# A change to a kernel

A Trainium2 kernel in raw Bass. Each change is traced through the code before it is run; then its result is given, and at the end why.

## The inputs

From the reference program:

~~~python
D_MODEL = 1024
BATCH = 1
SEQ = 512
DEPTH = 1
RET_HEADS = 4
RET_DK = 128
RET_DV = 256
RET_CHUNK = 128
DIFF_HEADS = 4
DIFF_DK = 128
DIFF_DV = 256
Q_BLOCK = 128
ROPE_THETA = 10000.0
N_GROUPS = 4
EXPERTS_PER_GROUP = 8
N_EXPERTS = 32
TOP_K = 2
D_EXPERT = 512
MOE_BLOCK = 128
EPS = 1e-6
RET_QK = 512
RET_V = 1024
DIFF_QK = 1024
DIFF_V = 1024
IN_OFFSETS = (512, 1024, 2048, 3072, 4096, 5120, 6144, 7168)
D_IN = 8192
CHUNK = 64
D_MIX = D_MODEL
ATTN_HEADS = 8
ATTN_KV_HEADS = 2
HEAD_DIM = 64
ATTN_GROUP = ATTN_HEADS // ATTN_KV_HEADS
WINDOW = 128
WIN_CHUNKS = WINDOW // CHUNK
BAND = (WIN_CHUNKS + 1) * CHUNK
D_ATTN = ATTN_HEADS * HEAD_DIM
D_KV = ATTN_KV_HEADS * HEAD_DIM
POOL_WINDOWS = (2, 4, 8, 16)
POOL_GROUPS = len(POOL_WINDOWS)
D_POOL = D_MIX - D_ATTN
POOL_GROUP_DIM = D_POOL // POOL_GROUPS
D_IN_2 = D_ATTN + 2 * D_KV + D_POOL
REL_BUCKETS = 32
REL_MAX_DIST = 128
PEER_KEYS = 128
PEER_EXPERTS = PEER_KEYS * PEER_KEYS
PEER_HEADS = 8
PEER_TOPK = 16
def setup_inputs(seed=0):
    out = dict(first_inputs(seed))
    for name, value in second_inputs(seed + 1).items():
        if name != "x":
            out[name + "_2"] = value
    return out
def setup_inputs(seed=0):
    import zlib
    import numpy as np
    out = dict(_drawn_inputs(seed))
    spreads = {}
    factors = {'lam_q1': 3.571,
     'lam_k1': 4.196,
     'lam_q2': 3.612,
     'lam_k2': 2.946,
     'diff_norm': 4.716,
     'b_router_group': 16.313,
     'b_router_expert': 4.253,
     'norm_final': 2.711,
     'norm1_g_2': 4.753,
     'q_norm_g_2': 8.0,
     'k_norm_g_2': 8.0,
     'attn_sinks_2': 8.0,
     'pool_scale_2': 14.675,
     'norm2_g_2': 64.0,
     'rel_bias_2': 4.399}
    for name, (base, spread) in spreads.items():
        noise = np.random.default_rng([zlib.crc32(name.encode()), seed]).standard_normal(out[name].shape)
        drawn = base * np.exp(spread * noise) if base else spread * noise
        out[name] = __import__('jax').numpy.asarray(drawn.astype(out[name].dtype))
    for name, factor in factors.items():
        out[name] = (out[name] * factor).astype(out[name].dtype)
    return out
~~~

## The kernel

This version passes the check below. Parts that the changes do not touch are left out, as marked.

~~~python
from contextlib import ExitStack
from dataclasses import dataclass
import concourse.bass as bass
from concourse import mybir
F32 = mybir.dt.float32
F32R = mybir.dt.float32r
I32 = mybir.dt.int32
U32 = mybir.dt.uint32
BF16 = mybir.dt.bfloat16
ACT = mybir.ActivationFunctionType
ALU = mybir.AluOpType
AX = mybir.AxisListType
P = 128
T = 512
TT = T // P
D = 1024
DC = D // P
# ... lines 18 to 23 left out
EXPERTS = 32
# ... lines 25 to 27 left out
SMALL = 64
PAIRS = 8
WHOLE = EXPERTS - 2 * PAIRS
TWICE = 3
C_AGAIN = WHOLE + PAIRS
# ... lines 33 to 48 left out
S_MOE = 22
# ... lines 50 to 59 left out
        self.sem, self.n = sem, 0
# ... lines 61 to 71 left out
    for slot in range(2):
# ... lines 73 to 89 left out
def pool_low(m, pool, s, slot, quarters=range(4)):
# ... lines 91 to 95 left out
def three_passes(pe, out, w, x, start, stop):
    pe.matmul(out, w[0], x[0], start=start, stop=False)
    pe.matmul(out, w[0], x[1], start=False, stop=False)
    return pe.matmul(out, w[1], x[0], start=False, stop=stop)
# ... lines 100 to 104 left out
def stage_mixer(nc, m):
# ... lines 106 to 111 left out
    units = [(h, t) for h in range(HEADS) for t in ORDER]
# ... lines 113 to 115 left out
    with ExitStack() as own:
        sb = lambda name, shape, dt=F32: own.enter_context(nc.sbuf_tensor("mx_" + name, shape, dt))
# ... lines 118 to 120 left out
        m.high, m.low = sb("slab_high", [P, 1, SLAB], F32R), sb("slab_low", [P, 1, SLAB], F32R)
# ... lines 122 to 127 left out
            ro = do = [beneath.enter_context(nc.sbuf_tensor(f"mx_o_{v}", [P, DC, T], F32R)) for v in ("high", "low")]
# ... lines 129 to 145 left out
        at = SWA_HEADS * VEC
# ... lines 147 to 158 left out
        gate = scratch[:, 4:6, :]
# ... lines 160 to 181 left out
            m.sem(f"ret_{v}") for v in ("turned", "valued", "scores", "weighted", "out", "squared", "total", "root", "normed"))
        lam_ready, lam_exp, ada_used, gated, gate_used, ro_final, ro_high, ro_low, merged_by = (
# ... lines 184 to 186 left out
            m.sem(f"diff_{v}") for v in ("turned", "valued", "scores", "maxed", "exped", "mixed", "swapped", "swapped_sb",
                                         "out", "squared", "total", "root", "normed"))
# ... lines 189 to 669 left out
        def _(dve):
# ... lines 671 to 726 left out
            def r_norm(i):
                dve.wait_ge(r_root, i + 1)
                chain(dve.reciprocal(r_std, r_std))
                for c in range(2):
                    last = dve.tensor_tensor(roT[:, 2 * i + c, :], r_bank[i % 2][c][:, :], r_std, ALU.mult)
# ... lines 732 to 740 left out
            def d_norm(i):
                dve.wait_ge(d_root, i + 1)
                chain(dve.reciprocal(d_std, d_std))
                for c in range(2):
                    last = dve.scalar_tensor_tensor(out=turned_out[:, c, :], in0=m.bank[c][:, :],
# ... lines 746 to 897 left out
def stage_route(nc, m, xT, hT, scale, shift):
    E = EXPERTS
    with ExitStack() as own:
        sb = lambda name, shape, dt=F32: own.enter_context(nc.sbuf_tensor("rt_" + name, shape, dt))
# ... lines 902 to 916 left out
        both = sb("both", [P, TT, E])
# ... lines 918 to 938 left out
        rows = sb("rows", [P, 2, D])
        root, spread_ready, spread, scaled, shifted, gx_ready, gx_done, hot_ready, ranked, placed, table, turned, rows_ready, cleared, named = (
# ... lines 941 to 954 left out
        def _(pool):
# ... lines 956 to 960 left out
            columns = moe_units()[2]
# ... lines 962 to 996 left out
        def _(act):
            act.activation(col_std[:, :], m.bank[4][:, 36 * TT:37 * TT], ACT.Sqrt, bias=m.eps[:, :], scale=1.0 / D).then_inc(root, 1)
            half = SLAB // 2
            for h in range(2):
                act.wait_ge(m.half_loaded[h], 16 + 16 * S_MOE)
                act.activation(m.high[:, 0, h * half:(h + 1) * half], m.half_slab[:, h, :], ACT.Copy).then_inc(m.highs, 2)
# ... lines 1003 to 1005 left out
            for t in range(TT):
                if t >= 2:
                    act.wait_ge(rows_out[t % 2], 16 * (t // 2))
                for i in range(2):
                    act.wait_ge(turned, 2 * t + i + 1)
                    act.activation(rows[:, t % 2, i * 512:(i + 1) * 512], m.bank[2 * (t % 2) + i][:, :], ACT.Copy).then_inc(rows_ready, 1)
# ... lines 1012 to 1015 left out
        def _(dve):
# ... lines 1017 to 1023 left out
            def first_low(h):
                dve.wait_ge(m.highs, 4 * S_MOE + 2 * h + 2)
                dve.tensor_tensor(m.low[:, 0, h * half:(h + 1) * half], m.half_slab[:, h, :],
                                  m.high[:, 0, h * half:(h + 1) * half].bitcast(F32), ALU.subtract).then_inc(m.lows, 2)
# ... lines 1028 to 1031 left out
            dve.tensor_tensor(spread_of[:, :, :], bcast(m.ident, 1, TT), bcast(col_std[:, :], 2, P), ALU.mult).then_inc(spread_ready, 1)
# ... lines 1033 to 1043 left out
            for t in range(TT):
                last = dve.tensor_tensor(e_in[:, t, :].rearrange("p (g e) -> p g e", g=GROUPS),
# ... lines 1046 to 1055 left out
            for k in range(2):
                last = dve.tensor_tensor(hot[:, k, :, :], bcast(iota[:, 0:E], 1, TT), bcast(picked[:, k, :], 2, E), ALU.is_equal)
# ... lines 1058 to 1082 left out
            src = over[:, :]
            a = 0
            step = 1
            while step < E:
                dve.tensor_copy(scan[:, a, 0:step], src[:, 0:step])
                chain(dve.tensor_tensor(scan[:, a, step:E], src[:, step:E], src[:, 0:E - step], ALU.add))
                src = scan[:, a, :]
# ... lines 1090 to 1093 left out
            main, again, beyond, lane = (blocks_of[:, i, :] for i in range(4))
# ... lines 1095 to 1159 left out
def moe_units():
    wholes = [0, 4, 1, 5, 2, 6, 3, 7] + list(range(8, WHOLE))
    units, places, columns = [], [], []
# ... lines 1163 to 1183 left out
def moe_products(units):
    gate, up, down = {0: 1}, {}, {}
    n = 1
    for u, unit in enumerate(units):
# ... lines 1188 to 1200 left out
    return gate, up, down
def moe_slots(units, gate, up, down):
    over = {}
    for u, unit in enumerate(units):
        for at, number in ((at_gate, gate), (at_up, up), (at_down, down)):
            over[at(unit.job)] = number[u]
    slot, free, held = {}, {}, [0, 0]
    for p in range(3 * EXPERTS):
        slot[p] = held.index(min(held))
        free[p] = held[slot[p]]
        held[slot[p]] = over[p]
    return slot, free
def stage_experts(nc, m):
    F = 512
    E = EXPERTS
    COUNT = 3 * E
    half = SLAB // 2
    units, places, columns = moe_units()
    gate_at, up_at, down_at = moe_products(units)
    slot, free = moe_slots(units, gate_at, up_at, down_at)
    UNITS, XS = len(units), len(columns)
    final = {unit.x: u for u, unit in enumerate(units) if unit.closes}
    opened = {u: unit.x for u, unit in enumerate(units) if unit.opens}
    turned, n = {}, 0
    for u, unit in enumerate(units):
        if unit.kind != "small":
            n += 1
            turned[u] = n
    agains = [u for u, unit in enumerate(units) if unit.kind == "again"]
# ... lines 1230 to 1242 stand in the diff
        d = m.dram
        slab_at = {at(j): (j, w) for j in range(E) for w, at in enumerate((at_gate, at_up, at_down))}
        def raw(p, h):
            if p % 3 == 2:
                return m.spare_slab[:, h * half:(h + 1) * half]
            return m.half_slab[:, 2 * (p % 3) + h, :]
        def wait_raw(engine, p, h):
            if p < 2:
                engine.wait_ge(m.half_loaded[2 * p + h], 16 + (16 * S_MOE if p == 0 else 0))
            else:
# ... lines 1253 to 1266 stand in the diff
            return (m.bank[7], m.bank[0]) if units[u].kind == "again" else (m.bank[2], m.bank[3])
        @block.sync
        def _(sp):
            number = {}
            for p in range(2, COUNT):
                j, w = slab_at[p]
                if j >= 1 and w == 0:
                    number[j] = sp.value_load(m.steer[0:1, places[j]:places[j] + 1], min_val=0, max_val=E - 1)
                for h in range(2):
                    if p >= 3:
                        sp.wait_ge(m.lows, slabs_before(p - 3) + 2 * h + 2)
                    part = slice(h * half, (h + 1) * half)
                    if j == 0:
                        src = m.weights[S_MOE + w][:, part]
                    else:
                        src = m.weights[bass.ds(number[j] * 3 + (S_MOE + w), 1)].rearrange("a p n -> (a p) n")[:, part]
                    sp.dma_start(raw(p, h), src).then_inc(m.moe_loaded[p % 3][h], 16)
        @block.gpsimd
        def _(pool):
            def store(v):
                pool.wait_ge(y_sb, 2 * final[v] + 2)
                pool.indirect_dma_start(
                    out=d.y_rows, out_offset=bass.IndirectOffsetOnAxis(ap=m.pairs[:, columns[v]:columns[v] + 1], axis=0),
                    in_=y[:, v % 2, :], in_offset=None, bounds_check=2 * T - 1, oob_is_err=False).then_inc(y_out[v % 2], 16)
            for v in range(2, XS):
                pool.wait_ge(xt_mm, 2 * (v - 1))
                pool.indirect_dma_start(
                    out=x[:, v % 2, :], out_offset=None, in_=d.h_rows,
                    in_offset=bass.IndirectOffsetOnAxis(ap=m.tokens[:, columns[v]:columns[v] + 1], axis=0),
# ... lines 1296 to 1301 left out
        def _(pe):
            def turn_x(v):
                pe.wait_ge(x_in[v % 2], 16 * (v // 2 + 1))
                if v >= 1:
                    pe.wait_ge(xt_low, 2 * v)
                for k in range(DC):
                    mm = pe.transpose(m.bank[4 + k // 4][:, (k % 4) * P:(k % 4 + 1) * P],
                                      x[:, v % 2, k * P:(k + 1) * P], m.ident)
                    if k % 4 == 3:
# ... lines 1311 to 1343 stand in the diff
                if h == 0:
                    pe.wait_ge(xt_low, 2 * units[u].x + 2)
                    if units[u].kind == "again":
# ... lines 1347 to 1359 stand in the diff
                p = at_down(units[u].job)
                s = slot[p]
                if ks[0] == 0:
                    pe.wait_ge(hidt_low, u + 1)
                    if units[u].kind == "again":
                        pe.wait_ge(gated, u + 2)
                    elif u >= 1:
                        pe.wait_ge(y_sb, 2 * u)
                banks = down_banks(u)
                for k in ks:
# ... lines 1370 to 1384 stand in the diff
            gate_half(0, 1)
            for u in range(UNITS):
                if units[u].kind == "again":
                    continue
                if units[u].kind == "twice":
                    gate_half(u + 1, 0)
                    gate_half(u + 1, 1)
# ... lines 1392 to 1412 left out
        def _(act):
            def highs(p):
                if free[p]:
                    act.wait_ge(done, free[p])
                for h in range(2):
                    wait_raw(act, p, h)
                    act.activation(m.high[:, slot[p], h * half:(h + 1) * half], raw(p, h), ACT.Copy).then_inc(m.highs, 2)
            def turned_of(u):
                if u in opened:
                    v = opened[u]
                    if v >= 2:
# ... lines 1424 to 1447 stand in the diff
                if unit.opens and unit.x >= 2:
                    act.wait_ge(y_out[par], 16 * (unit.x // 2))
# ... lines 1450 to 1457 stand in the diff
            silu(0)
            for u in range(UNITS):
                if units[u].kind == "again":
                    continue
                if units[u].kind == "twice":
                    out(u - 1)
                    silu(u + 1)
# ... lines 1465 to 1467 left out
                    hidden(u)
# ... lines 1469 to 1471 left out
                    hidden(u + 1)
                    out(u)
                else:
# ... lines 1475 to 1480 left out
                    hidden(u)
                    if ahead:
                        silu(u + 1)
                        if units[u + 1].kind == "twice":
                            turned_of(u + 2)
                        highs(at_up(units[u + 1].job))
                        if units[u + 1].kind != "twice":
# ... lines 1488 to 1490 left out
        def _(dve):
            def low(p, h):
                part = slice(h * half, (h + 1) * half)
                dve.wait_ge(m.highs, slabs_before(p) + 2 * h + 2)
                dve.tensor_tensor(m.low[:, slot[p], part], raw(p, h), m.high[:, slot[p], part].bitcast(F32),
                                  ALU.subtract).then_inc(m.lows, 2)
            def turned_of(u):
# ... lines 1498 to 1524 stand in the diff
            low(1, 0)
            low(1, 1)
            for u in range(UNITS):
                if units[u].kind == "again":
                    continue
                if units[u].kind == "twice":
                    low(at_gate(units[u + 2].job), 0)
                    hidden(u)
                    low(at_gate(units[u + 2].job), 1)
                    turned_of(u + 2)
                    hidden(u + 1)
                    low(at_down(units[u].job), 0)
                    hidden_low(u)
                    low(at_down(units[u].job), 1)
                    low(at_up(units[u + 2].job), 0)
                    low(at_up(units[u + 2].job), 1)
                    turned_of(u + 3)
                    hidden_low(u + 1)
                else:
                    ahead = u + 1 < UNITS
# ... lines 1545 to 1552 stand in the diff
                        if units[u + 1].kind == "twice":
                            turned_of(u + 2)
                        low(at_up(units[u + 1].job), 0)
# ... lines 1556 to 1561 stand in the diff
    elif x < 6:
        s, j = S_IN2 + 2, x - 4
    elif x < 10:
        s, j = S_IN2 + 1, x - 6
    else:
        s, j = S_OUT2 + (x - 10) // 4, (x - 10) % 4
    return m.weights[s][:, j * D:(j + 1) * D]
def peer_source(m, g):
    return m.weights[S_WQ + g // 4][:, (g % 4) * D:(g % 4 + 1) * D]
def stage_attend(nc, m, h, final_gain, gain):
    x_high, x_low = h
    H, RING, SLOTS_AHEAD = SWA_HEADS, 4, 8
    K_TILE, V_TILE, POOL_TILE, OUT_TILE, TILES = 4, 5, 6, 10, 18
    units = [(t, half) for t in range(TT) for half in range(2)]
    EARLY = 4
    with ExitStack() as own:
        sb = lambda name, shape, dt=F32: own.enter_context(nc.sbuf_tensor("at_" + name, shape, dt))
# ... lines 1579 to 1581 left out
        high, low = sb("high", [P, SLOTS_AHEAD, D], F32R), sb("low", [P, SLOTS_AHEAD, D], F32R)
# ... lines 1583 to 1592 left out
        rows = [part[:, :, :].rearrange("p a b -> p (a b)").rearrange("p (y d) -> p y d", d=D) for part in (sc, pT, sq, bias)]
# ... lines 1594 to 1616 left out
        block = own.enter_context(nc.Block(no_gpsimd_drain=True))
# ... lines 1618 to 1621 left out
        def _(sp):
            for t in range(TT):
                for i in range(2):
                    first = i * T + t * P
                    sp.dma_start(rows[t][:, i, :], d.y_rows[first:first + P, :]).then_inc(rows_in[t], 16)
# ... lines 1627 to 1638 left out
        def _(pool):
            for x in range(TILES):
                pool.wait_ge(highs, x + 1)
                if x >= SLOTS_AHEAD:
                    pool.wait_ge(done, x - SLOTS_AHEAD + 1)
                pool.tensor_tensor(low[:, x % SLOTS_AHEAD, :], raw[:, x % RING, :], high[:, x % SLOTS_AHEAD, :].bitcast(F32),
                                   ALU.subtract).then_inc(lows, 1)
            pool.wait_ge(turned, len(units))
            for g in range(4):
                pool.wait_ge(m.peer_highs, g + 1)
                pool.tensor_tensor(m.peer_low[:, g, :], raw[:, g, :], m.peer_high[:, g, :].bitcast(F32),
                                   ALU.subtract).then_inc(m.peer_lows, 1)
        @block.tensor
        def _(pe):
            def part(x, bank, ks, first, last):
# ... lines 1654 to 1670 left out
            def turn(u):
# ... lines 1672 to 1679 left out
                mm.then_inc(turned, 1)
# ... lines 1681 to 1701 left out
            def fill(u):
                if u < 4:
# ... lines 1704 to 1707 left out
                    part(POOL_TILE + u, m.bank[7], range(DC), 0, DC - 1).then_inc(done, 1)
# ... lines 1709 to 1751 left out
            for k in range(DC):
                pe.wait_ge(x_lows, k + 1)
                for j in range(4):
                    mm = part(j, m.bank[j], (k,), 0, DC - 1)
                    if k == DC - 1:
                        mm.then_inc(done, 1)
            part(K_TILE, m.bank[6], range(DC), 0, DC - 1).then_inc(done, 1)
            part(V_TILE, m.bank[7], range(DC), 0, DC - 1).then_inc(done, 1)
# ... lines 1760 to 1788 left out
            for j in range(6):
                part(OUT_TILE + j, m.bank[j], range(4), None, 3).then_inc(done, 1)
            for j in (6, 7):
                part(OUT_TILE + j, m.bank[j], range(DC), 0, DC - 1).then_inc(done, 1)
# ... lines 1793 to 1800 left out
        def _(act):
            def split(x):
                act.wait_ge(raw_in[x % RING], 16 * (x // RING + 1))
                if x >= SLOTS_AHEAD:
                    act.wait_ge(done, x - SLOTS_AHEAD + 1)
                act.activation(high[:, x % SLOTS_AHEAD, :], raw[:, x % RING, :], ACT.Copy).then_inc(highs, 1)
# ... lines 1807 to 1905 left out
        def _(dve):
# ... lines 1907 to 1946 left out
            def average(g):
                window = 2 << g
                dve.wait_ge(pool_sb, g + 1)
                src, step, a = poolT[:, g, :], 1, 0
                while step < window:
                    dve.tensor_copy(run[:, a, 0:step], src[:, 0:step])
                    chain(dve.tensor_tensor(run[:, a, step:T], src[:, step:T], src[:, 0:T - step], ALU.add))
                    src = run[:, a, :]
# ... lines 1955 to 2016 left out
            for k in range(DC):
                last = dve.scalar_tensor_tensor(out=m.xT[:, k, :], in0=m.xT[:, k, :], scalar=final_gain[:, k:k + 1],
# ... lines 2019 to 2063 left out
def stage_peer(nc, m, h, xT):
# ... lines 2065 to 2067 left out
    RING, ROWS_AHEAD = 4, 5
# ... lines 2069 to 2091 left out
    with ExitStack() as own:
        sb = lambda name, shape, dt=F32: own.enter_context(nc.sbuf_tensor("pe_" + name, shape, dt))
        raw = m.ring
        high, low = m.peer_high, m.peer_low
# ... lines 2096 to 2119 left out
        rows = sb("rows", [P, ROWS_AHEAD, D])
# ... lines 2121 to 2154 left out
        x_turned, own_out = m.sem("pe_x_turned"), m.sem("pe_own_out")
# ... lines 2156 to 2171 left out
        def _(sp):
            sp.dma_start(subkeys[:, :, :], d.subkeys).then_inc(keys_in, 16)
            for g in range(RING, CHUNKS):
                wait_low(sp, g - RING)
                if g < V0:
                    src = peer_source(m, g)
                else:
                    first = 4 * v_slab((g - V0) // 4) + g % 4
                    src = d.v_rows[first * P:(first + 1) * P, :]
# ... lines 2181 to 2206 left out
        def _(pe):
            def features(g, first, width):
                slot = g % RING
# ... lines 2210 to 2276 left out
            for v in range(N):
                g, n, j = V0 + v, v // 4, v % 4
                slot = g % RING
# ... lines 2280 to 2282 left out
                for i in (3, 4, 5, 0, 1, 2) if v == 0 else range(6):
                    t, half = i // 2, slice(i % 2 * HALF, (i % 2 + 1) * HALF)
                    own = slice(t * P, (t + 1) * P)
# ... lines 2286 to 2301 left out
        def _(act):
# ... lines 2303 to 2358 left out
            for u in range(N):
                g, n, j = U0 + u, u // 4, u % 4
                act.wait_ge(done, g + 1)
# ... lines 2362 to 2388 left out
                for t in range(1, TT):
                    if u == RANK * (t + 1) + LATER:
                        act.wait_ge(turned, t)
                        act.activation(e_turned[:, :, (t - 1) * P:t * P], m.bank[7][:, 0:3 * P].rearrange("p (i q) -> p i q", q=P),
                                       ACT.Copy).then_inc(turned_sb, 1)
# ... lines 2394 to 2412 left out
            act.wait_ge(x_turned, 1)
            for i in range(0, 6, 2):
                act.wait_ge(out_ready, i + 1)
                act.activation(y_dense(i), m.bank[i][:, :], ACT.Copy).then_inc(done_out[0], 1)
        @block.vector
        def _(dve):
            chain = lambda instruction: m.chain(dve, instruction)
            def take(g):
                dve.wait_ge(highs, g + 1)
                dve.tensor_tensor(low[:, g % RING, :], raw[:, g % RING, :], high[:, g % RING, :].bitcast(F32),
                                  ALU.subtract).then_inc(lows_dve, 1)
# ... lines 2424 to 2442 left out
            def second_rank(t, step):
# ... lines 2444 to 2482 left out
                elif step in (6, 7):
# ... lines 2484 to 2493 left out
                    if which == 0 and t >= 2:
                        dve.wait_ge(turned, t - 1)
# ... lines 2496 to 2520 left out
            def dot(k):
                slot = k % ROWS_AHEAD
                dve.wait_ge(row_in[slot], 16 * (k // ROWS_AHEAD + 1))
                dve.tensor_tensor_reduce(out=rows[:, slot, :], in0=rows[:, slot, :], in1=h_row[:, :], scale=1.0, scalar=0.0,
                                         op0=ALU.mult, op1=ALU.add, accum_out=row_act[:, k:k + 1]).then_inc(dots, 1)
            def add_row(k):
                r = N + k
                slot = r % ROWS_AHEAD
                dve.wait_ge(row_in[slot], 16 * (r // ROWS_AHEAD + 1))
                if k < 2:
                    dve.tensor_scalar(sums[:, k, :], rows[:, slot, :], row_coef[:, k:k + 1], None, ALU.mult).then_inc(adds, 1)
# ... lines 2532 to 2550 left out
            for k in range(DC + 2):
# ... lines 2552 to 2554 left out
                if k >= 2:
                    dve.wait_ge(rounded, k - 1)
                    dve.tensor_tensor(low_in[:, k - 2, :], work[:, k - 2, :], high_in[:, k - 2, :].bitcast(F32),
                                      ALU.subtract).then_inc(h_lows, 1)
# ... lines 2559 to 2579 left out
            for v in range(N):
# ... lines 2581 to 2593 left out
                if v == N - 2:
                    dve.wait_ge(x_turned, 1)
# ... lines 2596 to 2601 left out
def over_high(m, act, raw, s, q, highs):
    w = SLAB // 4
    act.activation(m.high[:, s % 2, q * w:(q + 1) * w], raw[:, q * w:(q + 1) * w], ACT.Copy).then_inc(highs, 1)
def over_low(m, dve, raw, s, q, highs, lows):
    w = SLAB // 4
    dve.wait_ge(highs, 4 * s + q + 1)
    dve.tensor_tensor(m.low[:, s % 2, q * w:(q + 1) * w], raw[:, q * w:(q + 1) * w],
                      m.high[:, s % 2, q * w:(q + 1) * w].bitcast(F32), ALU.subtract).then_inc(lows, 1)
def stage_overflow(nc, m):
    F = 512
# ... lines 2612 to 2618 stand in the diff
        raw = [m.half_slab[:, 0:2, :].rearrange("p a n -> p (a n)"), m.half_slab[:, 2:4, :].rearrange("p a n -> p (a n)"),
               m.spare_slab]
        raw_in = [m.sem(f"ov_raw{i}") for i in range(3)]
        x_in, xt_mm, xt_high, xt_low, highs, lows, used, gated, hid_ready, hidt_mm, hidt_high, hidt_low, y_sb, y_out = (
            m.sem(f"ov_{v}") for v in ("x_in", "xt_mm", "xt_high", "xt_low", "highs", "lows", "used", "gated", "hid", "hidt_mm",
                                       "hidt_high", "hidt_low", "y_sb", "y_out"))
        block = own.enter_context(nc.Block(no_gpsimd_drain=True))
# ... lines 2626 to 2632 left out
        def _(sp):
            for x in range(4):
                sp.dma_start(m.ring[:, x, :], attend_source(m, x)).then_inc(m.ring_in[x], 16)
            def body(b):
                e = sp.value_load(m.steer[0:1, EXPERTS + b:EXPERTS + b + 1], min_val=0, max_val=EXPERTS - 1)
                for i in range(3):
                    if b >= 1:
                        sp.wait_ge(lows, 12 * (b - 1) + 4 * i + 4)
                    sp.dma_start(raw[i], m.weights[bass.ds(e * 3 + (S_MOE + i), 1)].rearrange("a p n -> (a p) n")
# ... lines 2642 to 2646 left out
        def _(pool):
            def body(b):
# ... lines 2649 to 2654 left out
                pool.wait_ge(y_sb, 2 * b + 2)
# ... lines 2656 to 2660 left out
            for i in range(2):
                pool.wait_ge(m.moe_y_out[i], 16 * ((len(columns) + 1 - i) // 2))
        @block.tensor
        def _(pe):
            def body(b):
# ... lines 2666 to 2672 left out
                if b >= 1:
                    pe.wait_ge(gated, b)
                    pe.wait_ge(hid_ready, b)
                for i in range(2):
                    s = 3 * b + i
                    for k in range(DC):
# ... lines 2679 to 2682 left out
                        at, cols = slice(k * P, (k + 1) * P), slice(k * F, (k + 1) * F)
# ... lines 2684 to 2686 left out
                pe.wait_ge(hid_ready, b + 1)
                for k in range(4):
                    mm = pe.transpose(m.bank[6][:, k * P:(k + 1) * P], hid[:, k * P:(k + 1) * P], m.ident)
                mm.then_inc(hidt_mm, 1)
                pe.wait_ge(hidt_low, b + 1)
                if b >= 1:
                    pe.wait_ge(y_sb, 2 * b)
                s = 3 * b + 2
                for k in range(4):
                    pe.wait_ge(lows, 4 * s + k + 1)
                    for n in range(2):
                        at, cols = slice(k * P, (k + 1) * P), slice(k * D + n * F, k * D + (n + 1) * F)
# ... lines 2699 to 2703 left out
        def _(act):
# ... lines 2705 to 2711 left out
            def body(b):
                for n in range(2):
# ... lines 2714 to 2716 left out
                    act.activation(x_high[:, n * F:(n + 1) * F], m.bank[4 + n][:, :], ACT.Copy).then_inc(xt_high, 1)
# ... lines 2718 to 2720 left out
                if b >= 1:
                    act.wait_ge(hid_ready, b)
                act.activation(gate[:, :], m.bank[0][:, :], ACT.Silu).then_inc(gated, 1)
                high(b, 2)
                act.wait_ge(hidt_mm, b + 1)
                if b >= 1:
                    act.wait_ge(used, 3 * b)
                act.activation(hid_high[:, :], m.bank[6][:, :], ACT.Copy).then_inc(hidt_high, 1)
# ... lines 2729 to 2731 left out
                for n in range(2):
                    act.activation(y[:, n * F:(n + 1) * F], m.bank[2 + n][:, :], ACT.Copy).then_inc(y_sb, 1)
            each(act, body)
        @block.vector
        def _(dve):
# ... lines 2737 to 2739 left out
            def body(b):
                for n in range(2):
                    dve.wait_ge(xt_high, 2 * b + n + 1)
                    part = slice(n * F, (n + 1) * F)
                    dve.tensor_tensor(x_low[:, part], m.bank[4 + n][:, :], x_high[:, part].bitcast(F32),
                                      ALU.subtract).then_inc(xt_low, 1)
# ... lines 2746 to 2748 left out
                dve.wait_ge(gated, b + 1)
                dve.wait_ge(used, 3 * b + 2)
                if b >= 1:
                    dve.wait_ge(hidt_mm, b)
                dve.tensor_tensor(hid[:, :], gate[:, :], m.bank[1][:, :], ALU.mult).then_inc(hid_ready, 1)
                low(b, 2, (3,))
                dve.wait_ge(hidt_high, b + 1)
                dve.tensor_tensor(hid_low[:, :], m.bank[6][:, :], hid_high[:, :].bitcast(F32), ALU.subtract).then_inc(hidt_low, 1)
# ... lines 2757 to 2760 left out
def program(nc, d):
    with ExitStack() as ctx:
        m = Names()
        m.dram = d
        m.weights = d.weights
        held = lambda name: ctx.enter_context(nc.semaphore(name))
        m.sem = lambda name: nc.alloc_semaphore(name=name)
        keep = lambda name, shape, dt=F32: ctx.enter_context(nc.sbuf_tensor(name, shape, dt))
        m.psum = ctx.enter_context(nc.psum_tensor("psum", [P, 8, 512], F32))
        m.bank = [m.psum[:, i, :] for i in range(8)]
# ... lines 2771 to 2777 left out
        m.ident = m.const[:, C_IDENT:C_IDENT + P]
# ... lines 2779 to 2781 left out
        m.before = m.const[:, C_BEFORE:C_BEFORE + P]
        m.vec = keep("vec", [P, 5, DC])
        m.small = keep("small", [P, 6])
# ... lines 2785 to 2801 left out
        m.ring = keep("ring", [P, 4, D])
        m.run = keep("run", [P, 2, T])
        block_one = ctx.enter_context(ExitStack())
        m.half_slab = block_one.enter_context(nc.sbuf_tensor("half_slab_moe", [P, 4, SLAB // 2], F32))
        hT = block_one.enter_context(nc.sbuf_tensor("hT", [P, DC, T], F32))
        m.moe_y = block_one.enter_context(nc.sbuf_tensor("moe_y", [P, 2, D], F32))
        m.moe_y_out = [m.sem(f"moe_y{i}") for i in range(2)]
        tokens_of = block_one.enter_context(ExitStack())
        m.high, m.low = (tokens_of.enter_context(nc.sbuf_tensor(name, [P, 2, SLAB], F32R)) for name in ("slab_high_moe", "slab_low_moe"))
        m.moe_x = tokens_of.enter_context(nc.sbuf_tensor("moe_x", [P, 2, D], F32))
        m.moe_x_in = [m.sem(f"moe_x{i}") for i in range(2)]
# ... lines 2813 to 2819 stand in the diff
        block_one.close()
        nc.clear_and_free_semaphores(nc.allocated_since(before_stages))
        nc.all_engine_barrier()
        h = [keep("h_high", [P, DC, T], F32R), keep("h_low", [P, DC, T], F32R)]
        with ExitStack() as beneath:
            m.peer_low, m.peer_high = (beneath.enter_context(nc.sbuf_tensor(x, [P, 4, D], F32R)) for x in ("peer_low", "peer_high"))
        stage_attend(nc, m, h, m.vec[:, 2, :], m.vec[:, 3, :])
        stage_peer(nc, m, h, xT)
def kernel(**inputs):
# ... lines 2829 to 2850 left out
    kv = np.zeros((P, SLAB), np.float32)
# ... lines 2852 to 2859 left out
    weights = np.stack(slabs)
    def cols(v):
# ... lines 2862 to 2888 left out
    arrays = {
# ... lines 2890 to 2904 left out
        "small": np.concatenate([np.tile(a["q_norm_g_2"][0], 2)[:, None], np.tile(a["k_norm_g_2"][0], 2)[:, None],
# ... lines 2906 to 2920 left out
    scratch = lambda name, shape, dt=F32: nc.dram_tensor(name, shape, dt, kind="Internal").ap()
# ... lines 2922 to 2933 left out
~~~

## The check

Each version is built for the chip and then run in the instruction-level simulator with its race detector on. The run must end, and the outputs must be finite and agree with the reference within bounds. A version can fail by a data race, a semaphore race, a deadlock, NaN or inf, wrong values, a read of memory that it has not written, or a refusal by the build. The simulator fills memory that was never written with NaN and refuses most reads of bytes that still belong to an earlier tile.

## Change 1, to the kernel above

~~~diff
--- before.py
+++ after.py
@@ -1230,13 +1230,14 @@
     with ExitStack() as own:
         sb = lambda name, shape, dt=F32: own.enter_context(nc.sbuf_tensor("moe_" + name, shape, dt))
         x, x_in = m.moe_x, m.moe_x_in
-        x_high, x_low = m.moe_x_high, m.moe_x_low
+        x_parts = m.moe_x_parts
         gate = sb("gate", [P, 2, F])
         hid = sb("hid", [P, 2, F])
-        hid_high = sb("hid_high", [P, 2, F], F32R)
-        hid_low = sb("hid_low", [P, 2, F], F32R)
+        hid_parts = sb("hid_parts", [P, 2, 4, 2 * P], F32R)
+        fold, folded = sb("fold", [P, SMALL]), m.sem("moe_folded")
+        gate_small, hid_small = sb("gate_small", [P, 2, 4 * SMALL]), sb("hid_small", [P, 2, 4 * SMALL])
+        rows_sb = m.sem("moe_rows_sb")
         y, y_out = m.moe_y, m.moe_y_out
-        zeros, cleared = sb("zeros", [P, 4 * SMALL]), m.sem("moe_cleared")
         done, y_sb, xt_mm, xt_high, xt_low, gated, hid_ready, hidt_mm, hidt_high, hidt_low = (
             m.sem(f"moe_{v}") for v in ("done", "y_sb", "xt_mm", "xt_high", "xt_low", "gated", "hid", "hidt_mm", "hidt_high", "hidt_low"))
         block = own.enter_context(nc.Block(no_gpsimd_drain=True))
@@ -1253,14 +1254,36 @@
                 engine.wait_ge(m.moe_loaded[p % 3][h], 16 * (p // 3 + (1 if p % 3 == 2 else 0)))
         def slabs_before(p):
             return 4 * (S_MOE + p)
+        smalls = [u for u, unit in enumerate(units) if unit.kind == "small"]
+        number_of = {u: i for i, u in enumerate(smalls)}
         def small(u):
             return units[u].kind == "small"
-        def width(u):
-            return 4 * SMALL if small(u) else F
-        def lanes(u):
-            return slice(0, SMALL if small(u) else P)
-        def slots(u):
-            return SMALL if small(u) else P
+        def paired(v):
+            return columns[v] >= WHOLE and columns[v] < C_AGAIN
+        def x_whole(v, k):
+            return [x_parts[:, v % 2, k, 0:P], x_parts[:, v % 2, k, P:2 * P]]
+        def x_small(unit, k):
+            return x_parts[:, unit.x % 2, k, 2 * unit.lane:2 * unit.lane + P]
+        def x_part(v, n, part):
+            tile = x_parts[:, v % 2, 4 * n:4 * n + 4, :]
+            if paired(v):
+                return tile.rearrange("p k (e a t) -> p k e a t", e=2, a=2)[:, :, :, part, :]
+            return tile[:, :, part * P:(part + 1) * P]
+        def x_turned(v, n):
+            if paired(v):
+                return m.bank[4 + n].rearrange("p (k e t) -> p k e t", k=4, e=2)
+            return m.bank[4 + n].rearrange("p (k t) -> p k t", k=4)
+        def hid_whole(u, k):
+            return [hid_parts[:, u % 2, k, 0:P], hid_parts[:, u % 2, k, P:2 * P]]
+        def hid_part(u, part):
+            if small(u):
+                own = part if units[u].lane == 0 else 1 - part
+                return hid_parts[:, u % 2, :, own * SMALL:(own + 1) * SMALL]
+            return hid_parts[:, u % 2, :, part * P:(part + 1) * P]
+        def hid_source(u):
+            if small(u):
+                return hid_small[:, u % 2, :].rearrange("p (k t) -> p k t", k=4)
+            return m.bank[6].rearrange("p (k t) -> p k t", k=4)
         def gate_bank(u):
             return m.bank[7 if units[u].kind == "again" else 0]
         def down_banks(u):
@@ -1311,33 +1334,36 @@
                         mm.then_inc(xt_mm, 1)
             def turn_hid(u):
                 if small(u):
+                    fold_rows(u)
                     return
                 pe.wait_ge(hid_ready, u + 1)
                 for k in range(4):
                     mm = pe.transpose(m.bank[6][:, k * P:(k + 1) * P], hid[:, u % 2, k * P:(k + 1) * P], m.ident)
                 mm.then_inc(hidt_mm, 1)
-            def into_hidden_turned(unit, s, bank, h):
-                par = unit.x % 2
-                if h == 0:
-                    pe.matmul(bank[:, 0:4 * SMALL], zeros[:, 0:P].bitcast(F32R), zeros[:, :].bitcast(F32R), start=True, stop=False)
-                for k in range(4 * h, 4 * h + 4):
-                    at = slice(k * P + unit.lane, k * P + unit.lane + SMALL)
-                    for f in range(4):
-                        cols = slice(k * F + f * P, k * F + (f + 1) * P)
-                        mm = three_passes(pe, bank[:, f * SMALL:(f + 1) * SMALL], [m.high[:, s, cols], m.low[:, s, cols]],
-                                          [x_high[:, par, at], x_low[:, par, at]], False, k == DC - 1 and f == 3)
-                return mm
+            def fold_rows(u):
+                if u >= 1:
+                    if small(u - 1):
+                        pe.wait_ge(hid_ready, u)
+                    else:
+                        pe.wait_ge(hidt_low, u)
+                i = number_of[u]
+                for part, rows in enumerate((gate, hid)):
+                    pe.wait_ge(rows_sb, 2 * i + part + 1)
+                    for k in range(4):
+                        mm = pe.matmul(m.bank[6][:, (4 * part + k) * SMALL:(4 * part + k + 1) * SMALL],
+                                       rows[:, u % 2, k * P:(k + 1) * P], fold[:, :], start=True, stop=True)
+                mm.then_inc(folded, 1)
             def into_hidden(u, p, bank, h):
                 unit = units[u]
-                par, s = unit.x % 2, slot[p]
+                s = slot[p]
                 pe.wait_ge(m.lows, slabs_before(p) + 2 * h + 2)
-                if small(u):
-                    mm = into_hidden_turned(unit, s, bank, h)
-                else:
-                    for k in range(4 * h, 4 * h + 4):
-                        at, cols = slice(k * P, (k + 1) * P), slice(k * F, (k + 1) * F)
-                        mm = three_passes(pe, bank[:, :], [x_high[:, par, at], x_low[:, par, at]],
-                                          [m.high[:, s, cols], m.low[:, s, cols]], k == 0, k == DC - 1)
+                for k in range(4 * h, 4 * h + 4):
+                    cols = slice(k * F, (k + 1) * F)
+                    weights = [m.high[:, s, cols], m.low[:, s, cols]]
+                    if small(u):
+                        mm = two_passes(pe, bank[:, :], x_small(unit, k), weights, k == 0, k == DC - 1)
+                    else:
+                        mm = three_passes(pe, bank[:, :], x_whole(unit.x, k), weights, k == 0, k == DC - 1)
                 if h == 1:
                     mm.then_inc(done, 1)
             def gate_half(u, h):
@@ -1347,13 +1373,19 @@
                         if agains.index(u) >= 1:
                             pe.wait_ge(y_sb, 2 * agains[agains.index(u) - 1] + 2)
                     elif u >= 1:
-                        pe.wait_ge(gated, u)
+                        if small(u - 1):
+                            pe.wait_ge(rows_sb, 2 * number_of[u - 1] + 1)
+                        else:
+                            pe.wait_ge(gated, u)
                         if u - 2 in agains:
                             pe.wait_ge(y_sb, 2 * (u - 2) + 2)
                 into_hidden(u, at_gate(units[u].job), gate_bank(u), h)
             def up(u):
                 if u >= 1:
-                    pe.wait_ge(hid_ready, u)
+                    if small(u - 1):
+                        pe.wait_ge(rows_sb, 2 * number_of[u - 1] + 2)
+                    else:
+                        pe.wait_ge(hid_ready, u)
                 for h in range(2):
                     into_hidden(u, at_up(units[u].job), m.bank[1], h)
             def down(u, ks=range(4)):
@@ -1370,15 +1402,20 @@
                     if k % 2 == 0:
                         pe.wait_ge(m.lows, slabs_before(p) + k + 2)
                     for n in range(2):
-                        at, cols = slice(k * slots(u), (k + 1) * slots(u)), slice(k * D + n * F, k * D + (n + 1) * F)
-                        mm = three_passes(pe, banks[n][lanes(u), :], [hid_high[:, u % 2, at], hid_low[:, u % 2, at]],
-                                          [m.high[:, s, cols], m.low[:, s, cols]], k == 0, k == 3)
+                        cols = slice(k * D + n * F, k * D + (n + 1) * F)
+                        weights = [m.high[:, s, cols], m.low[:, s, cols]]
+                        if small(u):
+                            own = units[u].lane
+                            hids = [hid_parts[:, u % 2, k, own:own + SMALL], hid_parts[:, u % 2, k, SMALL - own:2 * SMALL - own]]
+                            mm = three_passes(pe, banks[n][0:SMALL, :], hids, weights, k == 0, k == 3)
+                        else:
+                            mm = three_passes(pe, banks[n][:, :], hid_whole(u, k), weights, k == 0, k == 3)
                 if ks[-1] == 3:
                     mm.then_inc(done, 1)
             def turn_x_of(u):
                 if u in opened:
                     turn_x(opened[u])
-            pe.wait_ge(cleared, 1)
+            pe.wait_ge(folded, 1)
             turn_x(0)
             gate_half(0, 0)
             turn_x(1)
@@ -1424,24 +1461,38 @@
                         act.wait_ge(done, up_at[final[v - 2]])
                     for n in range(2):
                         act.wait_ge(xt_mm, 2 * v + n + 1)
-                        act.activation(x_high[:, v % 2, n * F:(n + 1) * F], m.bank[4 + n][:, :], ACT.Copy).then_inc(xt_high, 1)
+                        act.activation(x_part(v, n, 0), x_turned(v, n), ACT.Copy).then_inc(xt_high, 1)
             def silu(u):
                 act.wait_ge(done, gate_at[u])
                 if u >= 2:
-                    act.wait_ge(hid_ready, u - 1)
-                w = width(u)
-                act.activation(gate[:, u % 2, 0:w], gate_bank(u)[:, 0:w], ACT.Silu).then_inc(gated, 1)
+                    if small(u - 2):
+                        act.wait_ge(folded, 2 + number_of[u - 2])
+                    else:
+                        act.wait_ge(hid_ready, u - 1)
+                if small(u):
+                    act.activation(gate[:, u % 2, :], gate_bank(u)[:, :], ACT.Copy).then_inc(rows_sb, 1)
+                else:
+                    act.activation(gate[:, u % 2, :], gate_bank(u)[:, :], ACT.Silu).then_inc(gated, 1)
+            def folded_silu(u):
+                if small(u):
+                    i = number_of[u]
+                    act.wait_ge(done, up_at[u])
+                    if u >= 2 and not small(u - 2):
+                        act.wait_ge(hidt_mm, turned[u - 2])
+                    act.activation(hid[:, u % 2, :], m.bank[1][:, :], ACT.Copy).then_inc(rows_sb, 1)
+                    act.wait_ge(folded, 2 + i)
+                    if u >= 2 and small(u - 2):
+                        act.wait_ge(hid_ready, u - 1)
+                    act.activation(gate_small[:, u % 2, :], m.bank[6][:, 0:4 * SMALL], ACT.Silu).then_inc(gated, 1)
             def hidden(u):
+                folded_silu(u)
+                if small(u):
+                    act.wait_ge(hid_ready, u + 1)
+                else:
+                    act.wait_ge(hidt_mm, turned[u])
                 if u >= 2:
                     act.wait_ge(done, down_at[u - 2])
-                w = width(u)
-                if small(u):
-                    act.wait_ge(hid_ready, u + 1)
-                    src = hid[:, u % 2, 0:w]
-                else:
-                    act.wait_ge(hidt_mm, turned[u])
-                    src = m.bank[6][:, :]
-                act.activation(hid_high[:, u % 2, 0:w], src, ACT.Copy).then_inc(hidt_high, 1)
+                act.activation(hid_part(u, 0), hid_source(u), ACT.Copy).then_inc(hidt_high, 1)
             def out(u):
                 unit = units[u]
                 par = unit.x % 2
@@ -1450,8 +1501,11 @@
                 act.wait_ge(done, down_at[u])
                 banks = down_banks(u)
                 for n in range(2):
-                    act.activation(y[unit.lane:unit.lane + slots(u), par, n * F:(n + 1) * F], banks[n][lanes(u), :],
-                                   ACT.Copy).then_inc(y_sb, 1)
+                    if small(u):
+                        act.activation(y[unit.lane:unit.lane + SMALL, par, n * F:(n + 1) * F], banks[n][0:SMALL, :],
+                                       ACT.Copy).then_inc(y_sb, 1)
+                    else:
+                        act.activation(y[:, par, n * F:(n + 1) * F], banks[n][:, :], ACT.Copy).then_inc(y_sb, 1)
             turned_of(0)
             turned_of(1)
             highs(1)
@@ -1498,27 +1552,30 @@
                 if u in opened:
                     v = opened[u]
                     for n in range(2):
-                        part = slice(n * F, (n + 1) * F)
                         dve.wait_ge(xt_high, 2 * v + n + 1)
-                        dve.tensor_tensor(x_low[:, v % 2, part], m.bank[4 + n][:, :], x_high[:, v % 2, part].bitcast(F32),
+                        dve.tensor_tensor(x_part(v, n, 1), x_turned(v, n), x_part(v, n, 0).bitcast(F32),
                                           ALU.subtract).then_inc(xt_low, 1)
             def hidden(u):
                 dve.wait_ge(gated, u + 1)
+                if small(u):
+                    i = number_of[u]
+                    dve.wait_ge(folded, 2 + i)
+                    if u >= 2 and small(u - 2):
+                        dve.wait_ge(hidt_high, u - 1)
+                    dve.tensor_tensor(hid_small[:, u % 2, :], gate_small[:, u % 2, :], m.bank[6][:, 4 * SMALL:8 * SMALL],
+                                      ALU.mult).then_inc(hid_ready, 1)
+                    return
                 dve.wait_ge(done, up_at[u])
                 if u >= 2:
                     if small(u - 2):
-                        dve.wait_ge(hidt_high, u - 1)
+                        dve.wait_ge(folded, 2 + number_of[u - 2])
                     else:
                         dve.wait_ge(hidt_mm, turned[u - 2])
-                w = width(u)
-                dve.tensor_tensor(hid[:, u % 2, 0:w], gate[:, u % 2, 0:w], m.bank[1][:, 0:w], ALU.mult).then_inc(hid_ready, 1)
+                dve.tensor_tensor(hid[:, u % 2, :], gate[:, u % 2, :], m.bank[1][:, :], ALU.mult).then_inc(hid_ready, 1)
             def hidden_low(u):
                 dve.wait_ge(hidt_high, u + 1)
-                w = width(u)
-                src = hid[:, u % 2, 0:w] if small(u) else m.bank[6][:, :]
-                dve.tensor_tensor(hid_low[:, u % 2, 0:w], src, hid_high[:, u % 2, 0:w].bitcast(F32),
-                                  ALU.subtract).then_inc(hidt_low, 1)
-            dve.memset(zeros[:, :], 0.0).then_inc(cleared, 1)
+                dve.tensor_tensor(hid_part(u, 1), hid_source(u), hid_part(u, 0).bitcast(F32), ALU.subtract).then_inc(hidt_low, 1)
+            dve.tensor_tensor(fold[:, :], m.ident[:, 0:SMALL], m.ident[:, SMALL:P], ALU.add).then_inc(folded, 1)
             turned_of(0)
             turned_of(1)
             dve.wait_ge(m.lows, slabs_before(1))
@@ -1545,8 +1602,11 @@
                     if ahead:
                         low(at_gate(units[u + 1].job), 0)
                         low(at_gate(units[u + 1].job), 1)
-                    hidden(u)
+                    if not small(u):
+                        hidden(u)
                     low(at_down(units[u].job), 0)
+                    if small(u):
+                        hidden(u)
                     hidden_low(u)
                     low(at_down(units[u].job), 1)
                     if ahead:
@@ -1556,6 +1616,9 @@
                         low(at_up(units[u + 1].job), 1)
                         if units[u + 1].kind != "twice":
                             turned_of(u + 2)
+def two_passes(pe, out, both, x, start, stop):
+    pe.matmul(out, both, x[0], start=start, stop=False)
+    return pe.matmul(out, both, x[1], start=False, stop=stop)
 def attend_source(m, x):
     if x < 4:
         s, j = S_IN2, x
@@ -2612,7 +2675,8 @@
     columns = moe_units()[2]
     with ExitStack() as own:
         sb = lambda name, shape, dt=F32: own.enter_context(nc.sbuf_tensor("ov_" + name, shape, dt))
-        x, x_high, x_low = m.moe_x[:, 0, :], m.moe_x_high[:, 0, :], m.moe_x_low[:, 0, :]
+        x = m.moe_x[:, 0, :]
+        x_high, x_low = (m.moe_x_parts[:, 0, 4 * i:4 * i + 4, :].rearrange("p k n -> p (k n)") for i in range(2))
         gate, hid = sb("gate", [P, F]), sb("hid", [P, F])
         hid_high, hid_low = sb("hid_high", [P, F], F32R), sb("hid_low", [P, F], F32R)
         y = sb("y", [P, D])
@@ -2813,7 +2877,7 @@
         stage_route(nc, m, xT, hT, m.scale[:, 1, :], m.mod[:, 24:32])
         m.spare_slab = hT[:, :, :].rearrange("p c t -> p (c t)")
         m.moe_loaded = [[m.sem(f"moe_loaded{i}_{h}") for h in range(2)] for i in range(3)]
-        m.moe_x_high, m.moe_x_low = (tokens_of.enter_context(nc.sbuf_tensor(f"moe_x_{x}", [P, 2, D], F32R)) for x in ("high", "low"))
+        m.moe_x_parts = tokens_of.enter_context(nc.sbuf_tensor("moe_x_parts", [P, 2, DC, 2 * P], F32R))
         stage_experts(nc, m)
         stage_overflow(nc, m)
         tokens_of.close()
~~~

### Trace

**1. Hunks in order.**
- Allocations: `x_parts` replaces x_high/x_low, and `hid_parts` [P,2,4,256] replaces hid_high/hid_low. New are `fold`, `gate_small`, `hid_small` and the semaphores `folded` and `rows_sb`. `zeros` and `cleared` go.
- Helpers: views of x_parts, hid_parts and banks 4 to 6.
- PE: `fold_rows` writes bank 6. `two_passes` serves small units. New waits appear in gate_half and up, and down gets new operands.
- ACT: silu copies rows for small units, `folded_silu` is new, and hidden and out are rewritten.
- DVE: turned_of, hidden and hidden_low change, and fold is built.
- DVE loop: hidden(u) of a small unit moves behind low(down, 0).
- `two_passes` is defined. Overflow views moe_x_parts. The program allocates moe_x_parts.

**2. Layout of x.** For a pair, `"p k (e a t)"` with e=2, a=2, t=64 gives [high0 | low0 | high1 | low1] per k. `x_small` takes `2 * unit.lane : +P`. Lane 0 reads 0:128 and lane 64 reads 128:256, each high then low of its own 64 tokens. Other tiles hold high at 0:128 and low at 128:256, matching `x_whole`. Bank 4+n holds chunks 4n to 4n+3, matching `4 * n:4 * n + 4`. The pair pattern has shape [128,4,2,64] on all sides, which is three free dimensions. `paired` assumes pair columns lie in 16..23; the lines filling `columns` are left out, though C_AGAIN = WHOLE + PAIRS fits that.

**3. Arithmetic.** Rows 0..63 of bank 0 become high·(wh+wl) and rows 64..127 low·(wh+wl). `fold[p,j]` is ident[p,j] + ident[p,64+j], so rows.T @ fold adds row j and row 64+j. The result has features on partitions and 64 tokens in columns. Eight outputs of 64 columns fill the 512 of bank 6. Each has start=True. The Trainium skill's PSUM page says such a start clears written bits of the bank but not data, and every group here is one matmul call, so nothing is lost. Silu follows the fold, as it must. Both operands are F32 with an fp32 PSUM output.

**4. Hidden halves.** Lane 0 puts high at 0:64 and low at 64:128. Lane 64 has `own = 1 - part`, so high is at 64:128 and low at 0:64. down reads `own:own+64` and `64-own:128-own`: for lane 64, that is 64:128 as high and 0:64 as low. These agree. The output is 64 partitions of banks 2 and 3, and `out` copies them to y[lane:lane+64].

**5. Is bank 6 free for a fold?** If u-1 is small, `hid_ready >= u` covers the DVE product of u-1, and that product waited on `gated`, so the ACT read ended too. If u-1 is whole, `hidt_low >= u` covers DVE, which itself followed hidt_high. A whole unit after a small one transposes after `hid_ready >= u + 1`, later still. ACT and DVE reads of bank 6 for one small unit are separated by `gated`. No bank conflict remains.

**6. Banks 0 and 1.** For small u-1, gate_half waits `rows_sb >= 2i+1` and up waits `2i+2`. ACT issues gate copy i in silu(u), hid copy i in hidden(u), then silu(u+1). For i=0, 1, 15 the counts are 1,2; 3,4; 31,32. Each wait names exactly its copy.

**7. Row buffers.** gate[u%2] is rewritten after `folded >= 2 + number_of[u - 2]` for a small u-2, or hid_ready u-1 for a whole one. hid written by ACT waits hidt_mm after a whole u-2. After a small u-2, ACT already waited for its fold. hid written by DVE waits for that same folded count. folded is 1 from DVE, then 2+i after small i. PE takes the first before adding its own, so the increments stay ordered.

**8. Small buffers.** gate_small waits hid_ready u-1, and hid_small waits hidt_high u-1. If u-2 is not small, the older unit's own waits in ACT hidden and DVE hidden_low already closed the reuse against the other engine's reads. DVE writes hid_small and then reads it in hidden_low: hidt_high u+1 arrives only after ACT waited hid_ready u+1, so the same-engine read is safe. ACT overwrites hid_parts after down_at[u-2].

**9. Does the moved hidden(u) deadlock?** DVE now waits for highs of down(u) before it serves ACT's hidden(u). If ACT issued those highs after hidden(u), both would stop. DVE's order is gate(u+1), down(u), up(u+1), with one cumulative count. Between ACT's `hidden(u)` and `highs(at_up(...))` the printed lines hold only silu and turned_of. The down highs therefore come earlier, in the omitted lines before hidden. They need one slot, released by up(u) or an earlier product, which PE has by then finished.

**10. Does PE reach the fold?** fold_rows needs silu(u), from ACT's previous trip, and the bank 1 copy, which needs up(u). gate_half(u+1), if it comes first, needs lows that DVE makes before hidden(u). PE's ordinary loop body is left out, but turn_hid already had a small branch, so it is called.

**11. `gated` changed meaning for small units.** down of an "again" unit waits `gated, u + 2`, to free bank 0. Were unit u+1 small, gated would come only after its fold, which PE issues later than this down: a deadlock. `wholes = [0, 4, 1, 5, 2, 6, ...]` with TWICE = 3 suggests that each repeated one is followed by a whole one. There silu still increments gated. The construction of units is left out, so this is the dependency with least proof.

**12. Removed names.** `width`, `lanes`, `slots`, `zeros` and `cleared` have no remaining printed use. PE's start wait becomes `folded >= 1`, which DVE gives after writing fold. two_passes is a module function, so its later definition is harmless.

**13. Overflow.** Slot 0 has 8×256 elements. Chunks 0..3 and 4..7 flatten to [P,1024] each, disjoint, and the experts' block has ended before this use.

**14. Space.** x_parts is 16384 bytes per partition, as before, and hid_parts is 8192, as before. Added are 256+2048+2048 bytes and 1024 go, a growth of 3328. The total cannot be formed, because persistent tensors are left out.

**15. Weighing.** No printed line shows a failure. The riskiest new access is the fold into bank 6, closed by the hid_ready/hidt_low waits of step 5. The unit order of step 11 and the space of step 14 remain as doubts. The forecast is that it passes.

Verdict before the run: it passes the check (chance of passing: 80 in 100).

### Result

The version passed the check.

## Why change 1 passed

A near version failed with a data race:

~~~text
PsumBankConflict: PSUM bank conflict (core 0): PE WRITE(psum) and the earlier Activation READ(psum) both use PSUM bank 6, partitions 0-31, and nothing orders them: the earlier instruction is Activation instruction #327 and engine PE is only synchronized with Activation instructions through #326.
Prior Instruction I-10208 : ACT Activation wait:S[moe_folded]>=2 out=[dt.float32@moe_gate_small_set:[[512, 128], [1, 256]]] in=[dt.float32@psum_set+3072:[[4096, 128], [1, 256]], 0, 1, 0] func=ActivationFunctionType.Silu  update:S[moe_gated]++1
[cut]
~~~

From that version to this one:

~~~diff
--- before.py
+++ after.py
@@ -1353,5 +1353,5 @@
                         mm = pe.matmul(m.bank[6][:, (4 * part + k) * SMALL:(4 * part + k + 1) * SMALL],
                                        rows[:, u % 2, k * P:(k + 1) * P], fold[:, :], start=True, stop=True)
-                    mm.then_inc(folded, 1)
+                mm.then_inc(folded, 1)
             def into_hidden(u, p, bank, h):
                 unit = units[u]
@@ -1467,5 +1467,5 @@
                 if u >= 2:
                     if small(u - 2):
-                        act.wait_ge(folded, 1 + 2 * number_of[u - 2] + 1)
+                        act.wait_ge(folded, 2 + number_of[u - 2])
                     else:
                         act.wait_ge(hid_ready, u - 1)
@@ -1481,5 +1481,5 @@
                         act.wait_ge(hidt_mm, turned[u - 2])
                     act.activation(hid[:, u % 2, :], m.bank[1][:, :], ACT.Copy).then_inc(rows_sb, 1)
-                    act.wait_ge(folded, 1 + 2 * i + 1)
+                    act.wait_ge(folded, 2 + i)
                     if u >= 2 and small(u - 2):
                         act.wait_ge(hid_ready, u - 1)
@@ -1560,5 +1560,5 @@
                 if small(u):
                     i = number_of[u]
-                    dve.wait_ge(folded, 1 + 2 * i + 2)
+                    dve.wait_ge(folded, 2 + i)
                     if u >= 2 and small(u - 2):
                         dve.wait_ge(hidt_high, u - 1)
@@ -1569,5 +1569,5 @@
                 if u >= 2:
                     if small(u - 2):
-                        dve.wait_ge(folded, 1 + 2 * number_of[u - 2] + 2)
+                        dve.wait_ge(folded, 2 + number_of[u - 2])
                     else:
                         dve.wait_ge(hidt_mm, turned[u - 2])
~~~

The weak place is bank 6 within one fold. `fold_rows` writes the gate sums to columns 0 to 255 and the hid sums to columns 256 to 511, all in one bank, and ACT reads the first half for Silu.

In the near version `mm.then_inc(folded, 1)` stood inside the loop over `part`. DVE's increment makes `folded` 1 and part 0 makes it 2. ACT's `1 + 2 * i + 1` is 2 for i = 0, so Silu could read columns 0 to 255 while PE still wrote part 1. The message shows exactly this read: `wait:S[moe_folded]>=2`, `in` at `psum_set+3072`, 256 elements, bank 6. PE was synchronized with ACT only through #326, likely the hid copy that `rows_sb` counts, and not with Silu, #327.

In the passing version the increment follows both parts. ACT waits `2 + i`, still 2 for i = 0, but now that value means all eight matmuls are complete. The next fold waits for `hid_ready` after a small unit, which lies behind DVE's `gated` wait, or for `hidt_low` after a whole one.

The deciding rule is the message's, and the skill's PSUM page agrees: a TensorE write and a ScalarE read in one bank and quadrant collide even at disjoint columns.

The trace in hindsight. The forecast was right. Step 5 closed reuse between folds and ACT against DVE, and step 7 counted `folded` as 1, then 2+i. Step 5 ended in "No bank conflict remains" without testing part 1's writes against the Silu read of part 0 within one fold, the pair that failed in the near version. The single increment closes it. Steps 9, 10 and 11 rested on left-out lines or a guess: where the down highs are issued, the ordinary PE loop body, and the unit order. The pass settles those for the simulator, along with the column numbering of step 2 and the space doubt of step 14. A chip run: not run.

To carry over. When one PSUM bank and quadrant collects several results of a matmul sequence and PE does not wait for the reader in between, check that the count another engine waits for before reading is reached only after the last of these writes, even if the columns read are already complete.
